# A change to a kernel

A Trainium2 kernel in raw Bass. Each change is traced through the code before it is run; then its result is given, and at the end why.

## The inputs

From the reference program:

~~~python
D_MODEL = 1024
BATCH = 1
SEQ = 2048
DEPTH = 1
D_MIX = D_MODEL
ATTN_WIDTH = D_MIX // 2
SSM_WIDTH = D_MIX - ATTN_WIDTH
QK_NOPE_DIM = 128
QK_ROPE_DIM = 64
V_HEAD_DIM = 128
N_ATTN_HEADS = ATTN_WIDTH // V_HEAD_DIM
Q_RANK = D_MODEL // 4
KV_RANK = D_MODEL // 8
ROPE_THETA = 10000.0
Q_BLOCK = 128
SSM_GROUP_CH = 16
SSM_GROUPS = SSM_WIDTH // SSM_GROUP_CH
SSM_STATE = 64
DT_MIN = 1e-3
DT_MAX = 1e-1
EPS = 1e-6
SPLITS = (Q_RANK, KV_RANK, QK_ROPE_DIM, ATTN_WIDTH, SSM_WIDTH, SSM_WIDTH)
D_IN = sum(SPLITS)
CTX_LEN = 256
GRID_W = 64
HEAD_DIM = 64
ATTN_HEADS = 8
ATTN_KV_HEADS = 2
GQA_GROUP = ATTN_HEADS // ATTN_KV_HEADS
RET_HEADS = 4
RET_QK_DIM = 64
RET_V_DIM = 128
ATTN_WIDTH_2 = ATTN_HEADS * HEAD_DIM
RET_WIDTH = RET_HEADS * RET_V_DIM
MIX_WIDTH = ATTN_WIDTH_2 + RET_WIDTH
PROJ_SIZES = (ATTN_WIDTH_2, ATTN_KV_HEADS * HEAD_DIM, ATTN_KV_HEADS * HEAD_DIM,
              RET_HEADS * RET_QK_DIM, RET_HEADS * RET_QK_DIM, RET_WIDTH, RET_WIDTH)
N_GROUPS = 4
def setup_inputs(seed=0):
    out = dict(first_inputs(seed))
    for name, value in second_inputs(seed + 1).items():
        if name != "x":
            out[name + "_2"] = value
    return out
def setup_inputs(seed=0):
    import zlib
    import numpy as np
    out = dict(_drawn_inputs(seed))
    spreads = {}
    factors = {'s5_lam_re': 64.0,
     'b_glu': 8.0,
     'ctx_2': 4.735,
     'c_ctx_2': 4.066,
     'b_ada_2': 6.044,
     'norm1_g_2': 5.173,
     'attn_q_norm_2': 8.0,
     'attn_k_norm_2': 8.0,
     'ret_gn_g_2': 8.0,
     'ret_gn_b_2': 8.0,
     'norm2_g_2': 4.031,
     'moe_b_grp_2': 8.0,
     'moe_b_exp_2': 27.973}
    for name, (base, spread) in spreads.items():
        noise = np.random.default_rng([zlib.crc32(name.encode()), seed]).standard_normal(out[name].shape)
        drawn = base * np.exp(spread * noise) if base else spread * noise
        out[name] = jnp.asarray(drawn.astype(out[name].dtype))
    for name, factor in factors.items():
        out[name] = (out[name] * factor).astype(out[name].dtype)
    return out
~~~

## The kernel

This version passes the check below. Parts that the changes do not touch are left out, as marked.

~~~python
import math
from contextlib import ExitStack
import numpy as np
import concourse.bass as bass
from concourse import mybir
F32 = mybir.dt.float32
I32 = mybir.dt.int32
F32R = mybir.dt.float32r
ALU = mybir.AluOpType
ACT = mybir.ActivationFunctionType
AX_X = mybir.AxisListType.X
ds = bass.ds
P = 128
BANK = 512
DM = 1024
KC = DM // P
SEQ = 2048
NT = SEQ // P
EPS = 1e-6
QR, KVR, RD = 256, 128, 64
H1, DN, DV = 4, 128, 128
AW = H1 * DV
SW = 512
SM = SW // P
D_IN = QR + KVR + RD + AW + 2 * SW
ZC = QR + KVR + RD
T8 = 8
NCH = SEQ // T8
NG, GC, NS = 32, 16, 64
# ... lines 30 to 38 left out
        self.i, self.b, self.n, self.first = i, b, n, isinstance(i, int) and i == 0
# ... lines 40 to 43 left out
def tile_at(i):
    return Tile(i, i % 2, i // 2)
# ... lines 46 to 71 left out
    def clear_spent(self, pool):
        while self.spent:
            pool.sem_clear(self.spent[0])
            self.cleared.append(self.spent.pop(0))
    def release(self):
        for sem in self.cleared:
            self.nc.release_semaphore(sem)
        self.spent.extend(self.sems)
    def sb(self, name, shape, dt=F32):
        return self.ctx.enter_context(self.nc.sbuf_tensor(f"{self.stage}_{name}", shape, dt))
    def ps(self, name, shape=(P, BANK), dt=F32):
        return self.ctx.enter_context(self.nc.psum_tensor(f"{self.stage}_{name}", list(shape), dt))
    def sem(self, name):
        self.sems.append(self.nc.alloc_semaphore(f"{self.stage}_{name}"))
        return self.sems[-1]
# ... lines 87 to 103 left out
GB = 8
DG = 2 * GB
HG = GB // 2
NDG = 2 * NG
POWERS = T8 + 1
TABLES = ("Bb", "Cf", "Bf", "Cb")
def project_1(nc, I, D, C):
    with ExitStack() as ctx:
# ... lines 112 to 150 left out
        S = {n: k.sem(n) for n in names}
        x_loaded, stored_1, stored_2 = ([k.sem(f"{n}{b}") for b in range(2)] for n in ("x_loaded", "stored_1_", "stored_2_"))
        w_cols = [(0, ZC)] + [(ZC + n * AW, ZC + (n + 1) * AW) for n in range(3)]
        w_loaded = [k.sem(f"w_loaded{n}") for n in range(4)]
        block = ctx.enter_context(nc.Block())
        def is_last(t):
            return isinstance(t.i, int) and t.i == NT - 1
        def after(t):
# ... lines 159 to 164 stand in the diff
                sp.wait_ge(sem, value)
                sp.sem_inc(S["sp_turn"], 1)
            def load_x(i, b):
                sp.dma_start(X[b][:], I["x"][ds(i * P, P), :]).then_inc(x_loaded[b], 16)
# ... lines 169 to 181 left out
            w_view = I["w_in"].rearrange("(k p) n -> p k n", p=P)
# ... lines 183 to 219 left out
            def store_table(c):
                rows = slice(c * P, (c + 1) * P)
# ... lines 222 to 315 left out
            tiles(pe, NT, tile, up=lambda: pe.wait_ge(S["weights_loaded"], 32))
# ... lines 317 to 602 left out
def attention(nc, C, stage, copied, heads, dv, key_tiles, scale, nope, key_sets, sets_of_head, value_parts, parts_of_head, load_query,
              query_dmas, values, out):
    with ExitStack() as ctx:
        k = Kit(nc, ctx, stage, C["spent"])
        nk = key_tiles * P
        groups = [(g, min(4, key_tiles - 4 * g)) for g in range((key_tiles + 3) // 4)]
        banks = len(groups)
        KX = [k.sb(f"KX{b}", [P, nk]) for b in range(2)]
        KT = k.sb("KT", [P, nk])
        KH = [k.sb(f"KH{n}", [P, nk], F32R) for n in range(len(key_sets))]
        KL = [k.sb(f"KL{n}", [P, nk], F32R) for n in range(len(key_sets))]
# ... lines 614 to 623 left out
        pS = k.ps("pS", (P, banks, BANK))
# ... lines 625 to 632 stand in the diff
        value_loads = value_parts(V)
        v_loaded = [k.sem(f"v_loaded{n}") for n in range(len(value_loads))]
        stored = [k.sem(f"stored{b}") for b in range(2)]
        block = ctx.enter_context(nc.Block())
# ... lines 637 to 643 left out
        def _(sp):
            wait = waiting_sp(sp, S["sp_turn"])
            for b in range(2):
                sp.sem_inc(stored[b], 16)
            load_query(sp, RQ, ds(0, P), S["q_loaded"])
            v_done = 0
            for h in range(heads):
# ... lines 651 to 656 stand in the diff
                    sp.dma_start(dst, src).then_inc(v_loaded[v_done], 16)
                    v_done += 1
            sp.wait_ge(S["q_split"], 1)
            load_query(sp, RQ, ds(P, P), S["q_loaded"])
# ... lines 661 to 678 left out
        def _(pool):
            def low_queries(t):
                pool.wait_ge(S["q_high"], t.i + 1)
                if not t.first:
                    pool.wait_ge(S["q_split"], t.i)
                if nope:
                    pool.tensor_tensor(QL[t.b][:], RQ[:, 1], QT[:, 1], ALU.subtract).then_inc(S["q_low"], 1)
                    pool.wait_ge(S["q_low"], t.i + 1)
                pool.tensor_tensor(QP[t.b][RD:P], RQ[RD:P, 0], QT[RD:P, 0], ALU.subtract).then_inc(S["q_split"], 1)
# ... lines 688 to 694 stand in the diff
            for h in range(heads):
                low_keys(h)
            pool.wait_ge(S["k_split"], len(key_sets))
# ... lines 698 to 701 left out
        def _(pe):
            def scores(t, h, g):
                u = unit(t, h)
                m = groups[g][1]
                if g == 0 and h == 0:
# ... lines 707 to 712 stand in the diff
                q = QP[t.b]
                products = [(q, KH[0 if nope else own]), (q, KL[0 if nope else own])]
                if nope:
                    products += [(QH[t.b], KH[own]), (QH[t.b], KL[own]), (QL[t.b], KH[own])]
# ... lines 717 to 725 left out
            def turn(t, h, b, g):
# ... lines 727 to 790 left out
        def _(dve):
# ... lines 792 to 794 left out
                dve.tensor_reduce(maxima[b][:, g:g + 1], pS[:, g, 0:groups[g][1] * P], AX_X, ALU.max).then_inc(S["maxima_ready"], 1)
# ... lines 796 to 798 left out
                dve.tensor_reduce(top[b][:], maxima[b][:], AX_X, ALU.max).then_inc(S["top_ready"], 1)
                dve.wait_ge(S["top_ready"], u + 1)
                dve.tensor_scalar(bias[b][:], top[b][:], -scale, None, ALU.mult).then_inc(S["bias_ready"], 1)
# ... lines 802 to 805 left out
                dve.tensor_copy(PT[:, 4 * g:4 * g + m, :].rearrange("p a b -> p (a b)"), pT[g % 2][:, 0:m * P]).then_inc(S["dve_moved"], 1)
# ... lines 807 to 817 left out
            def high_queries(t):
# ... lines 819 to 825 left out
                dve.tensor_copy(QP[t.b][0:RD], QT[0:RD, 0]).then_inc(S["q_high"], 1)
            def high_keys(h):
                for n in new_sets(h):
# ... lines 829 to 837 stand in the diff
                for h in range(heads):
# ... lines 839 to 864 left out
        for half in range(2):
# ... lines 866 to 869 left out
def s5(nc, I, D, C):
    TURNS = NG // HG
    HD2 = 2 * HG
    with ExitStack() as ctx:
        k = Kit(nc, ctx, "s5", C["spent"])
        d_col = k.sb("d_col", [P, NG])
        RING = 3
# ... lines 877 to 889 left out
        S = {n: k.sem(n) for n in names}
        x_loaded, t_loaded = ([k.sem(f"{n}{b}") for b in range(RING)] for n in ("x_loaded", "t_loaded"))
        c_loaded, L_dma, y_stored = ([k.sem(f"{n}{b}") for b in range(2)] for n in ("c_loaded", "L_dma", "y_stored"))
        block = ctx.enter_context(nc.Block())
# ... lines 894 to 920 left out
        def load_tables(eng, h):
            b, q, half = h % RING, h // 2, h % 2
            cols = slice(half * HG * POWERS * GC, (half + 1) * HG * POWERS * GC)
            for table, name in ((TV, "tv"), (TU, "tu")):
                src = D[name].rearrange("(c p) x -> p c x", p=P)[:, types * q:types * (q + 1), cols]
                eng.dma_start(table[b][:].rearrange("p w g n c -> p w (g n c)"), src).then_inc(t_loaded[b], 16)
            for t in range(T8):
                eng.dma_start(X[b][t * GC:(t + 1) * GC, :, :], u_view[t, :, h * HG:(h + 1) * HG, :]).then_inc(x_loaded[b], 16)
        def load_waves(eng, h):
            b, q, half = h % 2, h // 2, h % 2
            for wave, name in ((COS, "cos"), (SIN, "sin")):
                src = D[name].rearrange("(m p) x -> p m x", p=P)[:, 4 * q + half:4 * q + half + 3:2, :]
                eng.dma_start(wave[b][:].rearrange("p (d g) n -> p d (g n)", d=2), src).then_inc(c_loaded[b], 16)
        @block.sync
        def _(sp):
            def bands(h):
# ... lines 937 to 942 left out
                for t in range(T8):
                    rows = slice(t * GC, (t + 1) * GC)
                    sp.dma_start(LF[b][rows, :, t * GC:P], KS[b][:, 0:HG, 0:P - t * GC]).then_inc(L_dma[b], 16)
                    sp.dma_start(LB[b][rows, :, 0:(t + 1) * GC], KS[b][:, HG:HD2, P - (t + 1) * GC:P]).then_inc(L_dma[b], 16)
            def store(h):
                sp.wait_ge(S["y_moved"], 2 * (h + 1))
# ... lines 949 to 955 stand in the diff
                store(h)
            for b in range(2):
                sp.wait_ge(y_stored[b], 16 * T8 * (TURNS // 2))
# ... lines 959 to 1020 left out
        def _(act):
# ... lines 1022 to 1035 left out
            def move_outputs(h):
                if h >= 2:
                    act.wait_ge(y_stored[h % 2], 16 * T8 * (h // 2))
                for j in range(2):
                    n = 2 * h + j
                    act.wait_ge(S["y_ps"], n + 1)
# ... lines 1042 to 1050 stand in the diff
                    move_weights(h + 1)
                move_outputs(h)
                if h + 2 < TURNS:
                    load_waves(act, h + 2)
# ... lines 1055 to 1057 left out
        def _(dve):
            def scan(h):
                b, q, half = h % 2, h // 2, h % 2
# ... lines 1061 to 1079 left out
            shape = [GC, NG, GC]
# ... lines 1081 to 1088 left out
def mix_1(nc, I, D, C):
    with ExitStack() as ctx:
# ... lines 1091 to 1093 left out
        out_g, b_glu, half_b = k.sb("out_g", [P, KC]), k.sb("b_glu", [P, SM]), k.sb("half_b", [P, SM])
        post_g = k.sb("post_g", [P, DM])
        YS = k.sb("YS", [P, SM, T8, NCH])
# ... lines 1097 to 1108 left out
        ss_a, sd_a, r_a = (k.sb(n, [P, 1]) for n in ("ss_a", "sd_a", "r_a"))
        ss_m, ss_mt, sd_m, r_m = (k.sb(n, [P, w]) for n, w in (("ss_m", 2), ("ss_mt", 1), ("sd_m", 1), ("r_m", 1)))
        pG, pN, pTr = k.ps("pG"), k.ps("pN"), k.ps("pTr")
        pM = k.ps("pM", (P, 2, BANK))
        names = """small_loaded glu_loaded out_loaded y_loaded turn yt_ready inner_ready tanh_gelu v_ready glu_ps tanh_glu a_ready sq_ready norm_ps
            tanh_gates ssq_a std_ready std_n rs_ready cs_ready av_ready at_ps ca_ready m_ps ssm_ready sum_m std_m rm_ready tmp_ready
            x1_ready step half_ready w_high w_split ca_split cs_high cs_split""".split()
        S = {n: k.sem(n) for n in names}
        loaded, x_loaded, stored = ([k.sem(f"{n}{b}") for b in range(2)] for n in ("loaded", "x_loaded", "stored"))
        block = ctx.enter_context(nc.Block())
        flat = lambda t: t[:].rearrange("p a b -> p (a b)")
        @block.gpsimd
        def _(pool):
            k.clear_spent(pool)
        @block.sync
        def _(sp):
# ... lines 1125 to 1127 left out
            def load(t):
                tok, b = t.tokens(), t.b
                sp.dma_start(AO[b][:], D["ao"][tok, :]).then_inc(loaded[b], 16)
                sp.dma_start(GA[b][:], D["ga"][tok, :]).then_inc(loaded[b], 16)
# ... lines 1132 to 1145 stand in the diff
                sp.dma_start(D["x1"][t.tokens(), :], X1[t.b][:]).then_inc(stored[t.b], 16)
# ... lines 1147 to 1158 left out
            for b in range(2):
                sp.wait_ge(stored[b], 16 + 16 * (NT // 2))
        @block.vector
# ... lines 1162 to 1168 stand in the diff
                dve.tensor_tensor(ss_mt[:], ss_m[:, 0:1], ss_m[:, 1:2], ALU.add).then_inc(S["sum_m"], 1)
# ... lines 1170 to 1175 stand in the diff
                dve.wait_ge(S["tmp_ready"], t.i + 1)
                dve.wait_ge(x_loaded[t.b], 16 * t.n + 16)
# ... lines 1178 to 1186 left out
                dve.tensor_scalar(yh[:], yt[:], 0.5, None, ALU.mult).then_inc(S["yt_ready"], 1)
                dve.wait_ge(S["yt_ready"], 2 * i + 2)
                dve.tensor_scalar(y2[:], y2[:], 0.044715, 1.0, ALU.mult, ALU.add).then_inc(S["inner_ready"], 1)
                dve.wait_ge(S["inner_ready"], 2 * i + 1)
                dve.tensor_tensor(y2[:], y2[:], yt[:], ALU.mult).then_inc(S["inner_ready"], 1)
            def gelu(t):
                dve.wait_ge(S["tanh_gelu"], t.i + 1)
                if not t.first:
                    dve.wait_ge(S["glu_ps"], t.i)
                dve.scalar_tensor_tensor(v[:], th[:], 1.0, yh[:], ALU.add, ALU.mult).then_inc(S["v_ready"], 1)
# ... lines 1197 to 1202 stand in the diff
                dve.scalar_tensor_tensor(flat(tha), flat(tha), 1.0, GA[b][:], ALU.add, ALU.mult).then_inc(S["step"], 1)
                if more:
                    gelu_inner(Tile(i + 1, 1 - b, t.n + b))
                dve.wait_ge(S["tanh_glu"], i + 1)
# ... lines 1207 to 1209 left out
                dve.scalar_tensor_tensor(a[:], th2[:], 1.0, v[:], ALU.add, ALU.mult).then_inc(S["a_ready"], 1)
                dve.wait_ge(S["a_ready"], i + 1)
                dve.tensor_tensor(sq[:], a[:], a[:], ALU.mult).then_inc(S["sq_ready"], 1)
# ... lines 1213 to 1235 left out
                dve.tensor_tensor(CL[b][:, 0:SM, :].rearrange("p a b -> p (a b)"), pTr[:], CH[b][:, 0:SM, :].rearrange("p a b -> p (a b)").bitcast(F32),
                                  ALU.subtract).then_inc(S["ca_split"], 1)
                if not t.first:
# ... lines 1239 to 1246 stand in the diff
            last_stage(tile_at(NT - 1))
            add_x(tile_at(NT - 1))
        @block.scalar
        def _(act):
# ... lines 1251 to 1258 left out
            def tile(t):
# ... lines 1260 to 1288 left out
                act.activation(CH[b][:, SM:KC, :], CS[:], ACT.Copy).then_inc(S["cs_high"], 1)
            def last_stage_sqrt(t):
                last_stage(t)
# ... lines 1292 to 1298 stand in the diff
            gelu_tanh(tile_at(0))
# ... lines 1300 to 1352 left out
def modulations(nc, I, D, C, M):
    with ExitStack() as ctx:
        k = Kit(nc, ctx, "ada", C["spent"])
        PIECES = 4
        W = [k.sb(f"W{p}", [P, KC, BANK]) for p in range(PIECES)]
        cc, half = (k.sb(n, [P, KC, 2]) for n in ("cc", "half"))
# ... lines 1359 to 1365 left out
        S = {n: k.sem(n) for n in names}
        w_loaded = [k.sem(f"w_loaded{p}") for p in range(PIECES)]
        block = ctx.enter_context(nc.Block())
        mod = M["mod"]
        w_view = I["w_ada"].rearrange("(k p) n -> p k n", p=P)
        @block.gpsimd
        def _(pool):
            k.clear_spent(pool)
        @block.sync
        def _(sp):
            sp.dma_start(cc[:], I["c2"]).then_inc(S["loaded"], 16)
            for p in range(PIECES):
                sp.dma_start(W[p][:], w_view[:, :, p * BANK:(p + 1) * BANK]).then_inc(w_loaded[p], 16)
                if p == 0:
                    sp.dma_start(b_col[:], I["b_ada_col"]).then_inc(S["loaded"], 16)
                    sp.dma_start(g1[:], I["g1"]).then_inc(S["loaded"], 16)
        @block.scalar
        def _(act):
            act.wait_ge(S["loaded"], 48)
            act.activation(half[:], cc[:], ACT.Tanh, scale=0.5).then_inc(S["tanh_done"], 1)
            for p in range(PIECES):
                act.wait_ge(S["rows_ps"], p + 1)
                if p >= 2:
                    act.wait_ge(S["cols_ps"], p - 1)
                act.activation(R[p % 2][:], pr[p % 2][:], ACT.Copy).then_inc(S["row_moved"], 1)
# ... lines 1391 to 1413 left out
        def _(dve):
            dve.wait_ge(S["loaded"], 48)
            dve.wait_ge(S["tanh_done"], 1)
            dve.scalar_tensor_tensor(cs[:], half[:], 1.0, cc[:], ALU.add, ALU.mult).then_inc(S["silu"], 1)
            dve.wait_ge(S["silu"], 1)
            dve.tensor_scalar(cs[:], cs[:], 0.5, None, ALU.mult).then_inc(S["silu"], 1)
            dve.wait_ge(S["silu"], 2)
            dve.tensor_copy(both[:], bcast(cs[:].unsqueeze(3), [P, KC, 2, P // 2])).then_inc(S["cs_ready"], 1)
            for p in range(PIECES):
                dve.wait_ge(S["cols_ps"], p + 1)
                bias = bcast(b_col[:, 4 * p:4 * p + 4].unsqueeze(2), [P, 4, 2])
                columns = pc[p % 2][:].rearrange("p (m x y) -> p m x y", m=4, x=2)[:, :, :, 0]
                dve.tensor_tensor(mod[:, 4 * p:4 * p + 4, :], columns, bias, ALU.add).then_inc(S["cols_moved"], 1)
            dve.wait_ge(S["cols_moved"], PIECES)
            scale = mod[:, KC:2 * KC, :]
            dve.tensor_scalar(scale, scale, 1.0, None, ALU.add).then_inc(S["gains"], 1)
            dve.wait_ge(S["gains"], 1)
            dve.tensor_tensor(scale, scale, bcast(g1[:].unsqueeze(2), [P, KC, 2]), ALU.mult).then_inc(S["gains"], 1)
HA, HKV, HD = 8, 2, 64
HR, RV = 4, 128
# ... lines 1434 to 1439 left out
def project_2(nc, I, D, C, M):
    with ExitStack() as ctx:
# ... lines 1442 to 1457 left out
        TA = k.sb("TA", [P, 5, P])
        TR = k.sb("TR", [P, 4, P])
# ... lines 1460 to 1465 left out
        S = {n: k.sem(n) for n in names}
        x_loaded = [k.sem(f"x_loaded{b}") for b in range(2)]
        w_loaded = [k.sem(f"w_loaded{n}") for n in range(5)]
        block = ctx.enter_context(nc.Block())
        NTT = NT + NC2
# ... lines 1471 to 1482 left out
        def _(pool):
            k.clear_spent(pool)
# ... lines 1485 to 1489 left out
            def load_x(i, b, ctx_tile=False):
                src = I["ctx"][(i - NT) * P:(i - NT + 1) * P, :] if ctx_tile else D["x1"][ds(i * P, P), :]
                sp.dma_start(X[b][:], src).then_inc(x_loaded[b], 16)
# ... lines 1493 to 1666 left out
                dve.tensor_tensor(sq, Z[:, 0:NH, :], Z[:, 0:NH, :], ALU.mult).then_inc(S["sq_ready"], 1)
# ... lines 1668 to 1703 left out
def attention_2(nc, C, D):
    KT2 = NT + NC2
    NK = KT2 * P
# ... lines 1707 to 1710 left out
    RING = 4
# ... lines 1712 to 1714 left out
    scale = HD ** -0.5
    with ExitStack() as ctx:
        k = Kit(nc, ctx, "a2", C["spent"])
        KX = [k.sb(f"KX{g}", [P, NK]) for g in range(HKV)]
        KH = [k.sb(f"KH{g}", [P, NK], F32R) for g in range(HKV)]
        KL = [k.sb(f"KL{g}", [P, NK], F32R) for g in range(HKV)]
# ... lines 1721 to 1735 left out
        S = {n: k.sem(n) for n in names}
        k_loaded = [k.sem(f"k_loaded{g}") for g in range(HKV)]
        q_loaded = [k.sem(f"q_loaded{b}") for b in range(2)]
        stored = [k.sem(f"stored{b}") for b in range(2)]
        block = ctx.enter_context(nc.Block())
# ... lines 1741 to 1768 left out
        def _(pool):
            for b in range(2):
                pool.memset(QA2[b][0:HD].bitcast(F32), 0.0).then_inc(S["q_zeros"], 1)
            pool.memset(zeros[:], 0.0).then_inc(S["zeros_ready"], 1)
            for g in range(HKV):
                pool.memset(KL[g][0:HD, :].bitcast(F32), 0.0).then_inc(S["k_zeros"], 1)
            pool.wait_ge(S["k_zeros"], HKV)
            for g in range(HKV):
                pool.memset(KL[g][0:1, :].bitcast(F32), 1.0).then_inc(S["k_rows"], 1)
            pool.memset(V1[:, :, :, HD:2 * HD], 1.0).then_inc(S["v_ones"], 1)
            k.clear_spent(pool)
# ... lines 1780 to 1820 left out
                pe.matmul(pB[t % 2][:], KL[g][:, tile], QA2[i % 2][:, heads, :], start=False, stop=True).then_inc(S["s_ps"], 1)
# ... lines 1822 to 1869 left out
                dve.tensor_copy(KH[g][:], KX[g][:]).then_inc(S["k_high"], 1)
                dve.wait_ge(S["k_high"], g + 1)
                dve.tensor_tensor(KL[g][HD:P, :], KX[g][HD:P, :], KH[g][HD:P, :].bitcast(F32), ALU.subtract).then_inc(S["k_split"], 1)
# ... lines 1873 to 1878 left out
                dve.tensor_copy(QA1[b][0:HD], RQ[b][0:HD]).then_inc(S["q_high"], 1)
                dve.wait_ge(S["q_high"], i + 1)
                dve.tensor_tensor(QA1[b][HD:P], RQ[b][HD:P], QA2[b][HD:P].bitcast(F32), ALU.subtract).then_inc(S["q_split"], 1)
# ... lines 1882 to 1894 left out
                dve.tensor_reduce(top[u % 2][:], part[:], AX_X, ALU.max, negate=True).then_inc(S["top_ready"], 1)
# ... lines 1896 to 1924 left out
def retention(nc, I, D, C, M):
    with ExitStack() as ctx:
        k = Kit(nc, ctx, "r", C["spent"])
        NTT = NT + NC2
# ... lines 1929 to 1933 left out
        cols = k.sb("cols", [P, HR, 5])
# ... lines 1935 to 1937 left out
        KT = [k.sb(f"KT{b}", [P, NTT, HD]) for b in range(2)]
# ... lines 1939 to 1944 left out
        sd, rs, shift = (k.sb(n, [P, NT]) for n in ("sd", "rs", "shift"))
        W = [k.sb(f"W{b}", [P, KC, BANK]) for b in range(2)]
        alone = k.sb("alone", [P, KC, P])
        b_row, g2, row = (k.sb(n, [P, DM]) for n in ("b_row", "g2", "row"))
# ... lines 1949 to 1954 left out
        S = {n: k.sem(n) for n in names}
        kv_loaded, qk_loaded, w_loaded, stored = ([k.sem(f"{n}{b}") for b in range(2)] for n in ("kv_loaded", "qk_loaded", "w_loaded", "stored"))
        block = ctx.enter_context(nc.Block())
        w_view = I["w_ada"].rearrange("(k p) n -> p k n", p=P)
# ... lines 1959 to 1963 left out
        def _(pool):
            k.clear_spent(pool)
# ... lines 1966 to 2223 left out
NGRP, EPG = 4, 8
NE = NGRP * EPG
DE = 512
NL = NGRP + NE
NB = 2 * SEQ // P + NE - 1
# ... lines 2229 to 2234 stand in the diff
        w_out = k.sb("w_out", [P, KC, DM])
        w_r, b_r, gate = k.sb("w_r", [P, KC, NL]), k.sb("b_r", [P, NL]), k.sb("gate", [P, DM])
# ... lines 2237 to 2244 left out
        shift, scale = k.sb("shift", [P, DM]), k.sb("scale", [P, DM])
# ... lines 2246 to 2252 left out
        S = {n: k.sem(n) for n in names}
        loaded, a_loaded, x_loaded, stored = ([k.sem(f"{n}{b}") for b in range(2)] for n in ("loaded", "a_loaded", "x_loaded", "stored"))
        w_loaded = [k.sem(f"w_loaded{h}") for h in range(2)]
        block = ctx.enter_context(nc.Block())
# ... lines 2257 to 2261 left out
        def _(pool):
            k.clear_spent(pool)
        @block.sync
        def _(sp):
# ... lines 2266 to 2268 left out
            def load(t):
                b = t.b
                sp.dma_start(RT[b][:].rearrange("p (h d) -> p h d", d=RV), D["ret"].rearrange("(h p) x -> p h x", p=P)[:, :, ds(t.i * RV, RV)]).then_inc(loaded[b], 16)
            def load_attention(t):
                src = D["ao2"].rearrange("(c p) t -> p c t", p=P)[:, :, t.tokens()]
# ... lines 2274 to 2290 stand in the diff
                sp.dma_start(D["h"][t.tokens(), :], XH[t.b][:]).then_inc(stored[t.b], 16)
            def tile(t):
# ... lines 2293 to 2299 left out
                if not (isinstance(t.i, int) and t.i >= NT - 2):
                    wait(S["a_split"], t.i + 1)
                    load_attention(Tile(t.i + 2, t.b, t.n + 1))
            tiles(sp, NT, tile, last=3)
            store(tile_at(NT - 1))
            for b in range(2):
# ... lines 2306 to 2312 stand in the diff
                    pe.wait_ge(S["h_ready"], 2 * t.i)
                for c in range(KC):
                    tr = pe.transpose(pH[c // 4][:, (c % 4) * P:(c % 4 + 1) * P], XH[t.b][:, c * P:(c + 1) * P], C["ident"][:])
                    if c % 4 == 3:
# ... lines 2317 to 2323 stand in the diff
                mm.then_inc(S["l_ps"], 1)
            def branches_transposed(t):
                i, b = t.i, t.b
                pe.wait_ge(loaded[b], 16 * t.n + 16)
# ... lines 2328 to 2332 left out
            def tile(t):
# ... lines 2334 to 2338 left out
                for h in range(2):
                    cols = slice(h * BANK, (h + 1) * BANK)
# ... lines 2341 to 2396 left out
        def _(dve):
# ... lines 2398 to 2405 left out
            for h in range(2):
                for c in range(KC):
                    cols = slice(h * BANK, (h + 1) * BANK)
# ... lines 2409 to 2438 left out
def dispatch(nc, I, D, C, M):
    with ExitStack() as ctx:
        k = Kit(nc, ctx, "d", C["spent"])
        L = M["logits"]
        gl, el = L[:, :, 0:NGRP], L[:, :, NGRP:NL].rearrange("p t (g e) -> p t g e", g=NGRP)
        g1 = [k.sb(f"g1{n}", [P, NT, NGRP]) for n in range(3)]
        s1 = {n: k.sb(n, [P, NT]) for n in "gmax gsum pg m1 m2 r w den".split()}
        e4 = k.sb("e4", [P, NT, NGRP, EPG])
# ... lines 2447 to 2461 stand in the diff
        pw, pt, ps = k.ps("pw"), k.ps("pt"), k.ps("ps")
        names = "loaded exp1_in exp1 exp2_in exp2 step chosen ranks first_known w_loaded tokens_in rows_in listed".split()
        S = {n: k.sem(n) for n in names}
        block = ctx.enter_context(nc.Block())
        @block.gpsimd
        def _(pool):
# ... lines 2468 to 2475 stand in the diff
                src = I["moe_w_" + n].rearrange("e (p k) n -> p e (k n)", p=P)
                sp.dma_start(M["W"][n][0][:].unsqueeze(1), src[:, ds(first, 1), :]).then_inc(S["w_loaded"], 16)
            sp.wait_ge(S["w_loaded"], 32)
        @block.scalar
        def _(act):
            act.wait_ge(S["exp1_in"], 1)
            act.activation(g1[0][:], g1[0][:], ACT.Exp).then_inc(S["exp1"], 1)
            act.wait_ge(S["exp2_in"], 1)
# ... lines 2484 to 2490 stand in the diff
            pe.matmul(pt[:], C["ones"][:], m, start=True, stop=True).then_inc(S["ranks"], 1)
            pe.wait_ge(S["tokens_in"], 1)
            for q in range(4):
                pe.wait_ge(S["rows_in"], q + 1)
                for j in range(8 * q, 8 * q + 8):
                    mm = pe.matmul(ps[:, 0:NBT], in_row[:, j, :], in_block[:, j, :], start=j == 0, stop=j == 2 * NT - 1)
            mm.then_inc(S["listed"], 1)
        @block.vector
# ... lines 2499 to 2505 stand in the diff
                tt(scratch, scratch, bcast(rev[:].unsqueeze(1), shape), ALU.mult)
                do(dve.tensor_reduce(s1["w"][:], scratch, AX_X, ALU.max))
                tt(out, scratch, bcast(s1["w"][:].unsqueeze(2), shape), ALU.is_equal)
# ... lines 2509 to 2541 left out
# ... lines 2542 to 2547 stand in the diff
            tt(start[:], last[:], nblk[:], ALU.subtract)
# ... lines 2549 to 2567 left out
            shape = [P, 2 * NT, NBT]
# ... lines 2569 to 2579 left out
def experts(nc, I, D, C, M):
    with ExitStack() as ctx:
# ... lines 2582 to 2584 left out
        W = M["W"]
# ... lines 2586 to 2596 left out
        S = {n: k.sem(n) for n in names}
        w_high, w_low = ({n: k.sem(f"{what}_{n}") for n in kinds} for what in ("w_high", "w_low"))
        w_loaded = {n: [k.sem(f"w_loaded_{n}{b}") for b in range(len(W[n]))] for n in kinds}
        x_loaded, stored = ([k.sem(f"{n}{b}") for b in range(2)] for n in ("x_loaded", "stored"))
        block = ctx.enter_context(nc.Block())
# ... lines 2602 to 2616 left out
            def load(n, t, free=None):
                e = sp.value_load(M["block_expert"][0:1, ds(t.i, 1)], min_val=0, max_val=NE - 1)
                changed = M["block_new2" if n == "up" else "block_new"]
                new = None if isinstance(t.i, int) and t.i < len(W[n]) else sp.value_load(changed[0:1, ds(t.i, 1)], min_val=0, max_val=1)
                if free is not None:
                    wait(w_low[n], free)
                sp.dma_start(raw(n, t)[:].unsqueeze(1), view[n][:, ds(e, 1), :], cond=new).then_inc(raw_loaded(n, t)[0], 16)
# ... lines 2624 to 2628 left out
            load("gate", tile_at(1), 1)
# ... lines 2630 to 2645 left out
                sp.sem_inc(w_loaded["gate"][0], 16)
# ... lines 2647 to 2653 left out
        def _(pool):
            for i in range(NB + 1):
                if i == 2:
                    k.clear_spent(pool)
                if i >= 2:
                    pool.wait_ge(S["t_ps"], i - 1)
                pool.indirect_dma_start(out=XG[i % 2][:], out_offset=None, in_=D["h"],
                                        in_offset=bass.IndirectOffsetOnAxis(ap=M["slots"][:, i:i + 1], axis=0)).then_inc(x_loaded[i % 2], 16)
# ... lines 2662 to 2723 left out
                pe.sem_inc(S["t_ps"], 1)
# ... lines 2725 to 2779 left out
                act.sem_inc(w_high["gate"], 1)
# ... lines 2781 to 2788 left out
            high("gate", tile_at(0))
# ... lines 2790 to 2829 left out
                dve.sem_inc(w_low["gate"], 1)
# ... lines 2831 to 2836 left out
            low("gate", tile_at(0))
# ... lines 2838 to 2840 left out
def combine(nc, I, D, C, M, out):
    with ExitStack() as ctx:
        k = Kit(nc, ctx, "c", C["spent"])
        DEEP = 8
        gate, final_g = k.sb("gate", [P, DM]), k.sb("final_g", [P, DM])
# ... lines 2846 to 2849 left out
        S = {n: k.sem(n) for n in names}
        y1_loaded, y2_loaded, x_loaded, stored = ([k.sem(f"{n}{b}") for b in range(DEEP)] for n in ("y1_loaded", "y2_loaded", "x_loaded", "stored"))
        block = ctx.enter_context(nc.Block())
        @block.sync
        def _(sp):
            def load(i):
                sp.dma_start(X2[i % DEEP][:], D["x2"][i * P:(i + 1) * P, :]).then_inc(x_loaded[i % DEEP], 16)
# ... lines 2857 to 2872 left out
        def _(pool):
            for i in range(NT):
                b = i % DEEP
                if i >= DEEP:
                    pool.wait_ge(S["sum_ready"], i - DEEP + 1)
                pool.indirect_dma_start(out=Y2[b][:], out_offset=None, in_=D["yb"],
                                        in_offset=bass.IndirectOffsetOnAxis(ap=M["dest"][:, 1, i:i + 1], axis=0)).then_inc(y2_loaded[b], 16)
                if i >= DEEP:
                    pool.wait_ge(stored[b], 16 * (i // DEEP))
                pool.indirect_dma_start(out=Y1[b][:], out_offset=None, in_=D["yb"],
                                        in_offset=bass.IndirectOffsetOnAxis(ap=M["dest"][:, 0, i:i + 1], axis=0)).then_inc(y1_loaded[b], 16)
        @block.scalar
        def _(act):
            def norm(i):
                act.wait_ge(S["x3_ready"], i + 1)
                act.activation(junk[:], X2[i % DEEP][:], ACT.Square, accum_out=ssq[:, i:i + 1]).then_inc(S["ssq_done"], 1)
                act.wait_ge(S["ssq_done"], i + 1)
                act.activation(std[:, i:i + 1], ssq[:, i:i + 1], ACT.Sqrt, bias=C["eps"][:], scale=1 / DM).then_inc(S["std_ready"], 1)
            for i in range(NT):
                b = i % DEEP
                act.wait_ge(y1_loaded[b], 16 * (i // DEEP + 1))
                act.activation(Y1[b][:], Y1[b][:], ACT.Copy, scale=M["weights"][:, 0, i:i + 1]).then_inc(S["y1_ready"], 1)
                if i:
                    norm(i - 1)
            norm(NT - 1)
# ... lines 2898 to 2919 left out
def block_pair_kernel(nc, I, out):
    D = {}
    for name, rows, cols in (
        ("qn", H1 * DN, SEQ), ("kn", H1 * DN, SEQ), ("qr", H1 * RD, SEQ), ("kr", P, SEQ), ("v", SEQ, AW), ("ga", SEQ, AW),
        ("gs", SW, SEQ), ("u", SW, SEQ), ("y", SW, SEQ), ("ao", SEQ, AW), ("x1", SEQ, DM), ("gates", P, NROWS * DM),
        ("va", SEQ + CTX, KA), ("vr", HR * P, (NT + NC2) * RV), ("gr", HR * P, (NT + NC2) * RV), ("krt", HR * P, (NT + NC2) * HD),
        ("qka", QA + KA, SEQ + CTX), ("qkr", 2 * RQ, SEQ + CTX), ("ao2", QA, SEQ), ("ret", HR * P, NT * RV), ("x2", SEQ, DM),
        ("h", SEQ, DM), ("yb", NB * P, DM), ("tv", NT * P, GB * POWERS * GC), ("tu", NT * P, GB * POWERS * GC),
# ... lines 2928 to 2930 left out
    with ExitStack() as ctx:
# ... lines 2932 to 2936 left out
        loaded = k.sem("loaded")
        with nc.Block() as block:
            @block.sync
            def _(sp):
                sp.dma_start(C["ident"][:], I["ident"]).then_inc(loaded, 16)
                sp.dma_start(C["half_sign"][:], I["half_sign"]).then_inc(loaded, 16)
                sp.wait_ge(loaded, 32)
            @block.vector
            def _(dve):
                dve.memset(C["ones"][:], 1.0)
                dve.memset(C["eps"][:], EPS)
                dve.memset(C["one"][:], 1.0)
                dve.memset(C["half_pi"][:], math.pi / 2)
# ... lines 2950 to 2960 left out
        M["block_expert"] = k.sb("block_expert", [P, NBT], I32)
# ... lines 2962 to 2967 stand in the diff
            raw = Kit(nc, weights, "w", spent)
            M["W"] = {n: [raw.sb(f"{n}{b}", [P, KC * DE]) for b in range(2 if n == "up" else 1)] for n in ("gate", "up", "down")}
# ... lines 2970 to 2975 stand in the diff
    def rows(a):
# ... lines 2977 to 3045 left out
~~~

## The check

Each version is built for the chip and then run in the instruction-level simulator with its race detector on. The run must end, and the outputs must be finite and agree with the reference within bounds. A version can fail by a data race, a semaphore race, a deadlock, NaN or inf, wrong values, a read of memory that it has not written, or a refusal by the build. The simulator fills memory that was never written with NaN and refuses most reads of bytes that still belong to an earlier tile.

## Change 1, to the kernel above

~~~diff
--- before.py
+++ after.py
@@ -159,6 +159,9 @@
             return Tile(t.i + 1, 1 - t.b, t.n + t.b)
         def tables_at(i):
             return [i - 1] * (0 < i <= NT // 2) + [i] * (i >= NT // 2)
+        @block.gpsimd
+        def _(pool):
+            k.clear_spent(pool)
         @block.sync
         def _(sp):
             def wait(sem, value):
@@ -625,8 +628,10 @@
         pT = [k.ps(f"pT{b}") for b in range(2)]
         pO = k.ps("pO")
         act_moves, dve_moves = [2, 3], [g for g in range(banks) if g not in (2, 3)]
+        pool_keys = slice(0, nk * 3 // 8)
+        dve_keys = slice(nk * 3 // 8, nk)
         maxima = [k.sb(f"maxima{b}", [P, banks]) for b in range(2)]
-        names = """q_loaded q_masked q_high q_low k_masked q_split k_high k_split s_ps maxima_ready top_ready bias_ready p_ready t_ps act_moved dve_moved
+        names = """q_loaded q_masked q_high q_low k_masked q_split k_high k_split k_split_dve s_ps maxima_ready top_ready bias_ready p_ready t_ps act_moved dve_moved
             o_ps total_ready inverse_ready o_ready sp_turn copied""".split()
         S = {n: k.sem(n) for n in names}
         k_loaded = [k.sem(f"k_loaded{n}") for n in range(len(key_sets))]
@@ -651,6 +656,7 @@
                 for n in new_sets(h):
                     if n >= 2:
                         sp.wait_ge(S["k_split"], n - 1)
+                        sp.wait_ge(S["k_split_dve"], n - 1)
                     for rows, src in key_sets[n]:
                         sp.dma_start(KX[n % 2][rows, :], src).then_inc(k_loaded[n], 16)
                 for dst, src in value_loads[v_done:parts_of_head(h)]:
@@ -688,7 +694,7 @@
             def low_keys(h):
                 for n in new_sets(h):
                     pool.wait_ge(S["k_high"], n + 1)
-                    pool.tensor_tensor(KL[n][:], KX[n % 2][:], KT[:], ALU.subtract).then_inc(S["k_split"], 1)
+                    pool.tensor_tensor(KL[n][:, pool_keys], KX[n % 2][:, pool_keys], KT[:, pool_keys], ALU.subtract).then_inc(S["k_split"], 1)
             k.clear_spent(pool)
             low_queries(tile_at(0))
             pool.wait_ge(S["q_split"], 1)
@@ -707,6 +713,7 @@
                     pe.wait_ge(S["q_split"], t.i + 1)
                 if g == 0 and t.first:
                     pe.wait_ge(S["k_split"], sets_of_head(h))
+                    pe.wait_ge(S["k_split_dve"], sets_of_head(h))
                 if not (t.first and h == 0):
                     pe.wait_ge(S["p_ready"], (u - 1) * banks + g + 1)
                 own = sets_of_head(h) - 1
@@ -829,9 +836,11 @@
                     dve.wait_ge(k_loaded[n], 16 * len(key_sets[n]))
                     if n:
                         dve.wait_ge(S["k_split"], n)
+                        dve.wait_ge(S["k_split_dve"], n)
                     high_part(dve, KT[:], KX[n % 2][:]).then_inc(S["k_masked"], 1)
                     dve.wait_ge(S["k_masked"], n + 1)
                     dve.tensor_copy(KH[n][:], KT[:]).then_inc(S["k_high"], 1)
+                    dve.tensor_tensor(KL[n][:, dve_keys], KX[n % 2][:, dve_keys], KT[:, dve_keys], ALU.subtract).then_inc(S["k_split_dve"], 1)
             high_queries(tile_at(0))
             high_keys(0)
             def tile(t):
@@ -949,7 +958,10 @@
                 for t in range(T8):
                     sp.dma_start(y_view[t, :, h * HG:(h + 1) * HG, :], Y[h % 2][t * GC:(t + 1) * GC, :, :]).then_inc(y_stored[h % 2], 16)
             sp.dma_start(d_col[:], I["d_col"].rearrange("p a b -> p (a b)")).then_inc(S["d_loaded"], 16)
+            load_tables(sp, 1)
+            load_waves(sp, 1)
             bands(0)
+            load_tables(sp, 2)
             for h in range(TURNS):
                 if h + 1 < TURNS:
                     bands(h + 1)
@@ -1042,9 +1054,6 @@
                     act.activation(Y[h % 2][:, 2 * j:2 * j + 2, :].rearrange("p a b -> p (a b)"), pY[n % 2][:], ACT.Copy).then_inc(S["y_moved"], 1)
             load_tables(act, 0)
             load_waves(act, 0)
-            load_tables(act, 1)
-            load_waves(act, 1)
-            load_tables(act, 2)
             move_weights(0)
             for h in range(TURNS):
                 if h + 1 < TURNS:
@@ -1132,14 +1141,21 @@
                 sp.dma_start(GS[b][:], D["gs"].rearrange("(m p) t -> p m t", p=P)[:, :, tok]).then_inc(loaded[b], 16)
             def load_x(t):
                 sp.dma_start(XT[t.b][:], I["x"][t.tokens(), :]).then_inc(x_loaded[t.b], 16)
+            def load_states(half):
+                cols = slice(half * NCH // 2, (half + 1) * NCH // 2)
+                for m in range(SM):
+                    src = D["y"][m * P:(m + 1) * P, :].rearrange("p (t c) -> p t c", t=T8)
+                    sp.dma_start(YS[:, m, :, cols], src[:, :, cols]).then_inc(S["y_loaded"], 16)
+            load_states(0)
+            for dst, src in ((b_glu, "b_glu"), (out_g, "out_g")):
+                sp.dma_start(dst[:], I[src]).then_inc(S["small_loaded"], 16)
+            load(tile_at(0))
             sp.dma_start(w_glu[:], I["w_glu"].rearrange("(k p) n -> p k n", p=P)).then_inc(S["glu_loaded"], 16)
-            sp.dma_start(YS[:].rearrange("p m t c -> p m (t c)"), D["y"].rearrange("(m p) n -> p m n", p=P)).then_inc(S["y_loaded"], 16)
-            load(tile_at(0))
+            load_states(1)
+            load(tile_at(1))
             load_x(tile_at(0))
-            load(tile_at(1))
             load_x(tile_at(1))
-            for dst, src in ((b_glu, "b_glu"), (out_g, "out_g"), (post_g, "post_g")):
-                sp.dma_start(dst[:], I[src]).then_inc(S["small_loaded"], 16)
+            sp.dma_start(post_g[:], I["post_g"]).then_inc(S["small_loaded"], 16)
             sp.dma_start(WL[:].bitcast(F32), D["w_out"].rearrange("(k p) n -> p k n", p=P)).then_inc(S["out_loaded"], 16)
             def store(t):
                 wait(S["x1_ready"], t.i + 1)
@@ -1162,7 +1178,6 @@
         def _(dve):
             dve.memset(eps4[:], 4 * EPS)
             dve.memset(eps16[:], 16 * EPS).then_inc(S["step"], 1)
-            dve.wait_ge(S["y_loaded"], 16)
             def last_stage(t):
                 i, b = t.i, t.b
                 dve.wait_ge(S["ssm_ready"], i + 1)
@@ -1170,6 +1185,7 @@
                 dve.wait_ge(S["std_m"], i + 1)
                 dve.reciprocal(r_m[:], sd_m[:]).then_inc(S["rm_ready"], 1)
                 dve.wait_ge(S["rm_ready"], i + 1)
+                dve.wait_ge(S["small_loaded"], 48)
                 dve.wait_ge(stored[b], 16 * t.n + 16)
                 dve.scalar_tensor_tensor(X1[b][:], pM[:].rearrange("p a b -> p (a b)"), r_m[:], post_g[:], ALU.mult, ALU.mult).then_inc(S["tmp_ready"], 1)
             def add_x(t):
@@ -1197,6 +1213,8 @@
             def tile(t):
                 i, b = t.i, t.b
                 more = not (isinstance(i, int) and i == NT - 1)
+                if t.first:
+                    dve.wait_ge(S["y_loaded"], 32 * SM)
                 dve.wait_ge(S["tanh_gates"], i + 1)
                 dve.wait_ge(loaded[b], 48 * t.n + 48)
                 dve.scalar_tensor_tensor(thg[:], thg[:], 1.0, GS[b][:], ALU.add, ALU.mult)
@@ -1239,8 +1257,9 @@
                     add_x(t.before())
                 dve.wait_ge(S["cs_high"], i + 1)
                 dve.tensor_tensor(CL[b][:, SM:KC, :], CS[:], CH[b][:, SM:KC, :].bitcast(F32), ALU.subtract).then_inc(S["cs_split"], 1)
+            dve.wait_ge(S["y_loaded"], 16 * SM)
             gelu_inner(tile_at(0))
-            dve.wait_ge(S["small_loaded"], 48)
+            dve.wait_ge(S["small_loaded"], 32)
             dve.tensor_scalar(half_b[:], b_glu[:], 0.5, None, ALU.mult).then_inc(S["half_ready"], 1)
             gelu(tile_at(0))
             tiles(dve, NT, tile)
@@ -1292,7 +1311,7 @@
                 act.wait_ge(S["sum_m"], t.i + 1)
                 act.activation(sd_m[:], ss_mt[:], ACT.Sqrt, bias=C["eps"][:], scale=1 / DM).then_inc(S["std_m"], 1)
             def weights_high():
-                act.wait_ge(S["small_loaded"], 48)
+                act.wait_ge(S["small_loaded"], 32)
                 act.wait_ge(S["out_loaded"], 16)
                 for c in range(KC):
                     act.activation(WH[:, c, :], WL[:, c, :].bitcast(F32), ACT.Copy, scale=out_g[:, c:c + 1]).then_inc(S["w_high"], 1)
@@ -2229,6 +2248,8 @@
 NBT = NB + 2
 SURE = 2 * SEQ // P
 BIG = 1e30
+DISPATCH_CONSTANTS = "rev4 rev8 block_numbers upper token_numbers row_numbers".split()
+DISPATCH_SHAPES = ([P, NGRP], [P, EPG], [P, NBT], [P, P], [P, NT], [P, P])
 def mix_2(nc, I, D, C, M):
     with ExitStack() as ctx:
         k = Kit(nc, ctx, "m2", C["spent"])
@@ -2274,17 +2295,23 @@
                 sp.dma_start(CA[t.b][:], src).then_inc(a_loaded[t.b], 16)
             def load_x(t):
                 sp.dma_start(X1[t.b][:], D["x1"][t.tokens(), :]).then_inc(x_loaded[t.b], 16)
-            for i in range(2):
-                load(tile_at(i))
-                load_attention(tile_at(i))
-                load_x(tile_at(i))
+            w_view = I["w_out_2"].rearrange("(k p) n -> p k n", p=P)
+            def load_weight(h):
+                sp.dma_start(w_out[:, :, h * BANK:(h + 1) * BANK], w_view[:, :, h * BANK:(h + 1) * BANK]).then_inc(w_loaded[h], 16)
+            load(tile_at(0))
+            load_weight(0)
+            load_attention(tile_at(0))
+            load_weight(1)
+            load(tile_at(1))
+            load_attention(tile_at(1))
+            load_x(tile_at(0))
+            for row, dst in enumerate((gate, shift, scale)):
+                sp.dma_start(dst[:], D["gates"][:, row * DM:(row + 1) * DM]).then_inc(S["weights_loaded"], 16)
             for dst, src in ((w_r, "w_router"), (b_r, "b_router")):
                 sp.dma_start(dst[:], I[src]).then_inc(S["weights_loaded"], 16)
-            for row, dst in enumerate((gate, shift, scale)):
-                sp.dma_start(dst[:], D["gates"][:, row * DM:(row + 1) * DM]).then_inc(S["weights_loaded"], 16)
-            w_view = I["w_out_2"].rearrange("(k p) n -> p k n", p=P)
-            for h in range(2):
-                sp.dma_start(w_out[:, :, h * BANK:(h + 1) * BANK], w_view[:, :, h * BANK:(h + 1) * BANK]).then_inc(w_loaded[h], 16)
+            load_x(tile_at(1))
+            for name, dst in M["constants"].items():
+                sp.dma_start(dst[:], I[name]).then_inc(M["constants_loaded"], 16)
             def store(t):
                 wait(S["xh_ready"], t.i + 1)
                 sp.dma_start(D["x2"][t.tokens(), :], X2[t.b][:]).then_inc(stored[t.b], 16)
@@ -2306,7 +2333,6 @@
                 sp.wait_ge(stored[b], 32 + 32 * (NT // 2))
         @block.tensor
         def _(pe):
-            pe.wait_ge(S["weights_loaded"], 80)
             def transposed(t):
                 pe.wait_ge(S["xh_ready"], t.i + 1)
                 if not t.first:
@@ -2317,7 +2343,9 @@
                         tr.then_inc(S["h_ps"], 1)
             def logits(t):
                 pe.wait_ge(S["h_ready"], 2 * t.i + 2)
-                if not t.first:
+                if t.first:
+                    pe.wait_ge(S["weights_loaded"], 80)
+                else:
                     pe.wait_ge(S["l_moved"], t.i)
                 for c in range(KC):
                     mm = pe.matmul(pL[:, 0:NL], HT[:, c, :], w_r[:, c, :], start=c == 0, stop=c == KC - 1)
@@ -2447,15 +2475,13 @@
         sel, sel2, oh1, oh2, tmp8 = (k.sb(n, [P, NT, EPG]) for n in "sel sel2 oh1 oh2 tmp8".split())
         M1, M2, MM = (k.sb(n, [P, NT, NE]) for n in ("M1", "M2", "MM"))
         within, before, place = (k.sb(n, [P, NT, NE]) for n in ("within", "before", "place"))
-        rev4, rev8 = k.sb("rev4", [P, NGRP]), k.sb("rev8", [P, EPG])
-        mult, blocks_c = k.sb("mult", [P, NE, NT]), k.sb("blocks_c", [P, NBT])
+        rev4, rev8, blocks_c, upper, token, rows = (M["constants"][n] for n in DISPATCH_CONSTANTS)
+        mult = k.sb("mult", [P, NE, NT])
         cnt, nblk, last, start = (k.sb(n, [P, NE]) for n in "cnt nblk last start".split())
         cmp_ = k.sb("cmp", [P, NE, NT])
         cmpb = k.sb("cmpb", [P, NBT, NE])
         dest = k.sb("dest", [P, 2, NT])
         blk = k.sb("blk", [P, NBT])
-        upper = k.sb("upper", [P, P])
-        token, rows = k.sb("token", [P, NT]), k.sb("rows", [P, P])
         of_block, of_row = k.sb("of_block", [P, 2, NT]), k.sb("of_row", [P, 2, NT])
         in_block = k.sb("in_block", [P, 2 * NT, NBT])
         in_row = k.sb("in_row", [P, 2 * NT, P])
@@ -2468,8 +2494,7 @@
             k.clear_spent(pool)
         @block.sync
         def _(sp):
-            for dst, src in ((rev4, "rev4"), (rev8, "rev8"), (mult, "mult"), (blocks_c, "block_numbers"), (upper, "upper"), (token, "token_numbers"), (rows, "row_numbers")):
-                sp.dma_start(dst[:], I[src]).then_inc(S["loaded"], 16)
+            sp.dma_start(mult[:], I["mult"]).then_inc(S["loaded"], 16)
             sp.wait_ge(S["first_known"], 1)
             first = sp.value_load(M["block_expert"][0:1, 0:1], min_val=0, max_val=NE - 1)
             for n in ("gate", "up"):
@@ -2484,7 +2509,7 @@
             act.activation(s1["r"][:], s1["r"][:], ACT.Exp).then_inc(S["exp2"], 1)
         @block.tensor
         def _(pe):
-            pe.wait_ge(S["loaded"], 112)
+            pe.wait_ge(M["constants_loaded"], 16 * len(DISPATCH_CONSTANTS))
             pe.wait_ge(S["chosen"], 1)
             m = MM[:].rearrange("p t e -> p (t e)")
             pe.matmul(pw[:], upper[:], m, start=True, stop=True)
@@ -2499,7 +2524,7 @@
         def _(dve):
             do = in_turn(dve, S["step"])
             tt = lambda out, a, b, op: do(dve.tensor_tensor(out, a, b, op))
-            dve.wait_ge(S["loaded"], 112)
+            dve.wait_ge(M["constants_loaded"], 16 * len(DISPATCH_CONSTANTS))
             def first_of(out, values, top, rev, scratch, n):
                 shape = [P, NT, n]
                 tt(scratch, values, bcast(top.unsqueeze(2), shape), ALU.is_equal)
@@ -2542,6 +2567,7 @@
             for t in range(1, NT):
                 tt(before[:, t, :], before[:, t - 1, :], MM[:, t - 1, :], ALU.add)
             tt(cnt[:], before[:, NT - 1, :], MM[:, NT - 1, :], ALU.add)
+            dve.wait_ge(S["loaded"], 16)
             tt(cmp_[:], bcast(cnt[:].unsqueeze(2), [P, NE, NT]), mult[:], ALU.is_gt)
             do(dve.tensor_reduce(nblk[:], cmp_[:], AX_X, ALU.add))
             do(dve.tensor_tensor_scan(last[:], C["ones"][:, 0:NE], nblk[:], 0.0, ALU.mult, ALU.add))
@@ -2962,6 +2988,8 @@
         M["block_new2"] = k.sb("block_new2", [P, NBT], I32)
         M["block_new"] = k.sb("block_new", [P, NBT], I32)
         M["blocks_in_use"] = k.sb("blocks_in_use", [P, 1], I32)
+        M["constants"] = {n: k.sb(n, shape) for n, shape in zip(DISPATCH_CONSTANTS, DISPATCH_SHAPES)}
+        M["constants_loaded"] = k.sem("constants_loaded")
         mix_2(nc, I, D, C, M)
         M["slots"] = k.sb("slots", [P, NBT], I32)
         with ExitStack() as weights:
@@ -2970,6 +2998,12 @@
             dispatch(nc, I, D, C, M)
             experts(nc, I, D, C, M)
         combine(nc, I, D, C, M, out)
+        with nc.Block() as block:
+            @block.gpsimd
+            def _(pool):
+                k.clear_spent(pool)
+                pool.sem_clear(loaded)
+                pool.sem_clear(M["constants_loaded"])
 def laid_out(inp):
     c = np.ascontiguousarray
     f = np.float32
~~~

### Trace

1. Hunks in order.
- project_1: new `@block.gpsimd` calling `k.clear_spent(pool)`.
- attention: `KL[n]` is built in two column ranges, the second on DVE; new semaphore `k_split_dve`; added waits on SP, PE and DVE.
- s5: table and wave loads for h=1 and tables for h=2 move from ACT to SP (`t_loaded`, `x_loaded`, `c_loaded`).
- mix_1: `YS` is loaded in two halves on `y_loaded`; `small_loaded` is split into 32 and 48; waits move.
- mix_2: loads are reordered, dispatch constants are loaded, and the PE wait on `weights_loaded` moves into `logits`.
- dispatch: six constants come from `M["constants"]`; `mult` alone is on `loaded`.
- block_pair_kernel: allocates the constants and a semaphore; a final block clears semaphores.

2. project_1 clearing. `clear_spent` pops only semaphores that a finished stage put in `self.spent`. Nothing in project_1's own `S` is in that list, because `release` adds them. Could there be another Pool function in that block? The lines are partly left out, so this is not decided here.

3. attention, sizes. With key_tiles 16, `nk` = 2048, so `pool_keys` is 0..768 and `dve_keys` is 768..2048. The ranges are disjoint and cover the row. Both DVE inputs are SBUF tiles starting at partition 0, so the two-quadrant hang does not arise. The F32R output of an F32 subtract on DVE also occurs in attention_2's `KL` line.

4. attention, reuse of `KT`. For n=0 DVE masks into `KT`, waits `k_masked` 1, copies to `KH[0]`, then subtracts with `k_split_dve` → 1. For n=1 it waits `k_split` ≥ 1 and `k_split_dve` ≥ 1 before rewriting `KT`. Pool's read and DVE's own read are both finished by then. The same pair guards the last n.

5. attention, reuse of `KX`. SP reloads `KX[n % 2]` at n=2 after both counts reach 1, meaning set 0 is finished; n=3 needs 2. PE waits both at `sets_of_head(h)` before the first product, so both halves of `KL` are written. Can the new DVE wait lock? Pool's `low_keys` needs only `k_high`, which DVE raises before its own subtract. No cycle results.

6. s5. SP issues tables 1 and waves 1, then `bands(0)`, then tables 2. Slots are h % 3 = 1 and 2, waves slot 1; ACT's h=0 loads use slot 0 of each, so no slot semaphore is shared by two open loads. `bands(0)` copies `KS[0]`, made from h=0, whose loads ACT issues first. `bands(1)` follows loads 1 already issued. Later `load_waves(act, 3)` comes after `move_outputs(1)`, which waits `y_ps` 4, so waves 1 are already consumed. The rest of ACT's table loading is left out.

7. mix_1, shapes. NCH = 2048/8 = 256. `load_states(0)` covers c 0..128 and `load_states(1)` c 128..256. Destination `YS[:, m, :, cols]` is [128, 8, 128] and the source, viewed as `p (t c) -> p t c`, matches. Four DMAs per half, each +16: 64 per half, 128 in all, agreeing with `16 * SM` and `32 * SM`.

8. mix_1, does `y_loaded` ≥ 64 mean half 0? The SP sequence is `load_states(0)` (+64), two small loads, `load(tile_at(0))`, `w_glu`, then `load_states(1)` (+64). No SP wait stands between these printed lines. The DVE line is `dve.wait_ge(S["y_loaded"], 16 * SM)`, followed by `gelu_inner(tile_at(0))`.
Eight DMAs can therefore be in flight on one semaphore with a wait at half the total. The Trainium skill's DMA page states that completion is not FIFO per issuing engine, and that two DMAs in flight sharing a semaphore let the later one's early increments fill the earlier one's count. For example, 60 increments from half 0 plus 4 from half 1 meet 64 while some engines still write c 0..128. No line excludes this. The wait can be met by different increments.

9. Does the old code do this? It issued one `YS` DMA and waited 16, its total. So the fault is new.

10. mix_1, `small_loaded`. `b_glu` and `out_g` give 32; `post_g` later gives 16 on the same semaphore, again with no SP wait between. DVE waits 32 before `b_glu`, ACT waits 32 before scaling by `out_g`. With k < 16 engines HWDGE posts 16 − k at once; with k = 16 it climbs by ones; either way `post_g` can contribute to 32. It is the same kind of fault. The 48 wait in `last_stage` is a total and is sound.

11. mix_1, the second `y_loaded` wait. `32 * SM` = 128 is the full total, placed in `tile` under `t.first`, before `gelu_inner` of tile 1. That one closes.

12. mix_2. `weights_loaded` receives 3 + 2 DMAs = 80, and PE waits 80 at the first `logits`, the first printed read of `w_r`. `w_out` halves keep separate `w_loaded[h]`; ACT's wait on them is left out. Constants are written once into tiles of the outer scope.

13. dispatch. The unpacking order rev4, rev8, block_numbers, upper, token_numbers, row_numbers fits the six names, and the shapes match the removed tiles. PE and DVE wait 96 = 16·6, a full total. `mult` is read after `loaded` ≥ 16, its single DMA. The six tiles hold about 1.4 KB per partition for longer; the total during experts cannot be formed from the printed lines.

14. Final block. `loaded` and `constants_loaded` were last waited on in closed blocks, so the clears meet no open wait.

15. Weighing. The attention split and the moved s5 loads close. The one clear fault is the intermediate wait on a semaphore shared by DMAs in flight together, met first at `y_loaded` ≥ 64 or `small_loaded` ≥ 32. It is possible on some schedules rather than certain, but a race detector looks for possibilities. Its data consequence would be a race on `YS` or `b_glu`; the root is the ambiguous count. The remaining doubt is whether the detector treats DMAs of one queue as ordered. The forecast is a semaphore race.

Verdict before the run: it fails with a semaphore race (chance of passing: 21 in 100).

### Result

The version failed with a semaphore race.

~~~text
SemaphoreRace: DVE (I-7173) waits for semaphore $230 m1_y_loaded >= 64, which can be met by SP (I-7040) (incremented it to 16), SP (I-7041) (incremented it to 32), SP (I-7042) (incremented it to 48), SP (I-7043) (incremented it to 64) and also by SP (I-7050) (incremented it to 80), SP (I-7051) (incremented it to 96), SP (I-7052) (incremented it to 112), SP (I-7053) (incremented it to 128): on hardware the wait may pass after either.
~~~

## Trying a fix

Steps 8 and 10 found this fault. The DVE wait `m1_y_loaded >= 64` can be met by SP I-7040 to I-7043, the first half, or with help from I-7050 to I-7053, the second. Each of these partial waits gets its own count, so the second half of `YS` and `post_g` both get new semaphores.

~~~diff
--- before.py
+++ after.py
@@ -1120,5 +1120,5 @@
         pG, pN, pTr = k.ps("pG"), k.ps("pN"), k.ps("pTr")
         pM = k.ps("pM", (P, 2, BANK))
-        names = """small_loaded glu_loaded out_loaded y_loaded turn yt_ready inner_ready tanh_gelu v_ready glu_ps tanh_glu a_ready sq_ready norm_ps
+        names = """small_loaded post_loaded glu_loaded out_loaded y_loaded y_rest_loaded turn yt_ready inner_ready tanh_gelu v_ready glu_ps tanh_glu a_ready sq_ready norm_ps
             tanh_gates ssq_a std_ready std_n rs_ready cs_ready av_ready at_ps ca_ready m_ps ssm_ready sum_m std_m rm_ready tmp_ready
             x1_ready step half_ready w_high w_split ca_split cs_high cs_split""".split()
@@ -1146,5 +1146,5 @@
                 for m in range(SM):
                     src = D["y"][m * P:(m + 1) * P, :].rearrange("p (t c) -> p t c", t=T8)
-                    sp.dma_start(YS[:, m, :, cols], src[:, :, cols]).then_inc(S["y_loaded"], 16)
+                    sp.dma_start(YS[:, m, :, cols], src[:, :, cols]).then_inc(S["y_rest_loaded" if half else "y_loaded"], 16)
             load_states(0)
             for dst, src in ((b_glu, "b_glu"), (out_g, "out_g")):
@@ -1156,5 +1156,5 @@
             load_x(tile_at(0))
             load_x(tile_at(1))
-            sp.dma_start(post_g[:], I["post_g"]).then_inc(S["small_loaded"], 16)
+            sp.dma_start(post_g[:], I["post_g"]).then_inc(S["post_loaded"], 16)
             sp.dma_start(WL[:].bitcast(F32), D["w_out"].rearrange("(k p) n -> p k n", p=P)).then_inc(S["out_loaded"], 16)
             def store(t):
@@ -1186,5 +1186,5 @@
                 dve.reciprocal(r_m[:], sd_m[:]).then_inc(S["rm_ready"], 1)
                 dve.wait_ge(S["rm_ready"], i + 1)
-                dve.wait_ge(S["small_loaded"], 48)
+                dve.wait_ge(S["post_loaded"], 16)
                 dve.wait_ge(stored[b], 16 * t.n + 16)
                 dve.scalar_tensor_tensor(X1[b][:], pM[:].rearrange("p a b -> p (a b)"), r_m[:], post_g[:], ALU.mult, ALU.mult).then_inc(S["tmp_ready"], 1)
@@ -1215,5 +1215,5 @@
                 more = not (isinstance(i, int) and i == NT - 1)
                 if t.first:
-                    dve.wait_ge(S["y_loaded"], 32 * SM)
+                    dve.wait_ge(S["y_rest_loaded"], 16 * SM)
                 dve.wait_ge(S["tanh_gates"], i + 1)
                 dve.wait_ge(loaded[b], 48 * t.n + 48)
~~~

Each of the waits at 64, 64, 32 and 16 now asks for the full total of its semaphore, so no other DMA can help to meet it. Two more semaphores are taken in `mix_1`, probably within the supply. A left-out wait on an old total would deadlock, and later stages may hide a fault that the first run never reached. The printed waits suggest neither, so a pass is likely. Chance of passing: 80 in 100.

The patched version passed the check.

The run confirms that the race on `m1_y_loaded` is gone and that no left-out wait needed the old totals; it was not run on a chip. The patch cures the fault: every printed wait on the split counts is now a full total, and the order of the loads and the early start on half 0 are kept. It costs two semaphores. The `post_loaded` hunks were not tested alone, so their need is not proven by a run.

## Why change 1 failed

The rule that decides the case is on the Trainium skill's DMA page: a DMA's engines finish independently, so a later DMA's early increments can fill an earlier one's count. Before change 1 one `YS` DMA was waited at its full 16, and `small_loaded` at its full 48.

A run on the chip could go wrong: by the page's rule, `gelu_inner` could read part of `YS` not yet landed. The engine skew must span the loads between the halves, and how often that happens was not measured.

The trace in hindsight. Step 8 decided it, and its 60 + 4 example is sound. Steps 9 and 11 hold too. Recounted: 768 of 2048, 80, 96, 128, and 349 words × 4 = 1396 bytes in step 13.

Step 10's second fault, `small_loaded` at 32 with `post_g` able to contribute, is absent from the patched version; the message does not name it, and no run tested it alone. The result settles step 15's doubt: the detector does not take DMAs issued by SP as completing in order.

Step 3's `key_tiles` 16, step 6's `KS[0]` origin and its claim that waves 1 are consumed, and step 12's `w_out` rest on left-out lines; steps 6 and 12 say of some of their lines that they are left out.

To carry over. When one load is split so that compute starts on the first part, look on each DMA semaphore for increments that a wait does not count. Each of them must be ordered after the wait, or after the increments that the wait counts have arrived. Where neither holds, give each part its own semaphore or add such an order; a wait for the full total has no such increment.
